# New buffers for the ReLU'd indexer scores in the sparse-attention score stage

A Trainium2 kernel in Tile, reviewed for correctness before it was run.

## The reference

~~~python
import math
import jax, jax.numpy as jnp
from jax import lax
import numpy as np
D_MODEL = 1024
BATCH = 1
SEQ = 512
DEPTH = 1
CHUNK = 64
SSD_EXPAND = 2
SSD_INNER = SSD_EXPAND * D_MODEL
SSD_HEADDIM = 64
SSD_HEADS = SSD_INNER // SSD_HEADDIM
SSD_GROUPS = 4
SSD_STATE = 128
SSD_CONV = 4
SSD_XBC = SSD_INNER + 2 * SSD_GROUPS * SSD_STATE
SSD_CHUNK = CHUNK
ATT_HEADS = 16
ATT_HEADDIM = 64
ATT_LATENT = 256
IDX_HEADS = 8
IDX_HEADDIM = 64
TOPK_MAX = 256
Q_BLOCK = 128
REL_BUCKETS = 32
REL_MAX_DIST = 128
D_FF = 2816
FFN_CONV = 3
DN_ALPHA = (2.0 * DEPTH) ** 0.25
DN_BETA = (8.0 * DEPTH) ** -0.25
LN_EPS = 1e-5
kernel_name = "hybrid_ssd_dsa_gated_deepnorm_block"
def _in_split_sizes():
    return (SSD_INNER, SSD_XBC, SSD_HEADS,
            ATT_HEADS * ATT_HEADDIM, ATT_LATENT, IDX_HEADS * IDX_HEADDIM, IDX_HEADDIM, IDX_HEADS,
            D_MODEL, D_MODEL)
def _split_points():
    pts, acc = [], 0
    for s in _in_split_sizes()[:-1]:
        acc += s
        pts.append(acc)
    return pts
def _layernorm(x, g, b):
    xf = x.astype(jnp.float32)
    mu = jnp.mean(xf, -1, keepdims=True)
    var = jnp.mean(jnp.square(xf - mu), -1, keepdims=True)
    return ((xf - mu) * lax.rsqrt(var + LN_EPS) * g + b).astype(x.dtype)
def _rmsnorm(x, g):
    xf = x.astype(jnp.float32)
    return (xf * lax.rsqrt(jnp.mean(xf * xf, -1, keepdims=True) + LN_EPS) * g).astype(x.dtype)
def _causal_dwconv(x, w, b):
    K, C = w.shape
    y = lax.conv_general_dilated(x, w[:, None, :].astype(x.dtype), window_strides=(1,),
                                 padding=[(K - 1, 0)], dimension_numbers=('NWC', 'WIO', 'NWC'),
                                 feature_group_count=C)
    return y + b
def _t5_bucket(rel):
    nb = REL_BUCKETS // 2
    max_exact = nb // 2
    bucket = jnp.where(rel > 0, nb, 0)
    n = jnp.abs(rel)
    nf = jnp.maximum(n, 1).astype(jnp.float32)
    large = max_exact + (jnp.log(nf / max_exact) / math.log(REL_MAX_DIST / max_exact)
                         * (nb - max_exact)).astype(jnp.int32)
    large = jnp.minimum(large, nb - 1)
    return bucket + jnp.where(n < max_exact, n, large)
def _ssd_scan(X, a, Bm, Cm):
    Bsz, L, H, P = X.shape
    nc = L // SSD_CHUNK
    E = H // SSD_GROUPS
    X = X.reshape(Bsz, nc, SSD_CHUNK, SSD_GROUPS, E, P)
    a = a.reshape(Bsz, nc, SSD_CHUNK, SSD_GROUPS, E).transpose(0, 3, 4, 1, 2)
    Bm = Bm.reshape(Bsz, nc, SSD_CHUNK, SSD_GROUPS, SSD_STATE)
    Cm = Cm.reshape(Bsz, nc, SSD_CHUNK, SSD_GROUPS, SSD_STATE)
    a_cum = jnp.cumsum(a.astype(jnp.float32), axis=-1)
    causal = jnp.tril(jnp.ones((SSD_CHUNK, SSD_CHUNK), dtype=bool))
    seg = a_cum[..., :, None] - a_cum[..., None, :]
    decay = jnp.exp(jnp.where(causal, seg, -jnp.inf))
    cb = jnp.einsum('bclgn,bcsgn->bgcls', Cm, Bm)
    y_diag = jnp.einsum('bgecls,bcsgep->bclgep', cb[:, :, None] * decay, X)
    decay_states = jnp.exp(a_cum[..., -1:] - a_cum).transpose(0, 3, 4, 1, 2)
    states = jnp.einsum('bclgn,bclgep->cbgepn', Bm, X * decay_states[..., None])
    chunk_decay = jnp.exp(a_cum[..., -1]).transpose(3, 0, 1, 2)
    def step(carry, inp):
        st, dec = inp
        return carry * dec[..., None, None] + st, carry
    init = jnp.zeros(states.shape[1:], states.dtype)
    _, prev = lax.scan(step, init, (states, chunk_decay))
    y_off = jnp.einsum('bclgn,cbgepn->bclgep', Cm, prev) * \
        jnp.exp(a_cum).transpose(0, 3, 4, 1, 2)[..., None]
    return (y_diag + y_off).reshape(Bsz, L, H, P)
def _ssd_branch(z, xbc, dt, conv_w, conv_b, dt_bias, A_log, D_skip, norm_g):
    Bsz, L, _ = z.shape
    xbc = jax.nn.silu(_causal_dwconv(xbc, conv_w, conv_b))
    xs, Bm, Cm = jnp.split(xbc, [SSD_INNER, SSD_INNER + SSD_GROUPS * SSD_STATE], axis=-1)
    xs = xs.reshape(Bsz, L, SSD_HEADS, SSD_HEADDIM)
    Bm = Bm.reshape(Bsz, L, SSD_GROUPS, SSD_STATE)
    Cm = Cm.reshape(Bsz, L, SSD_GROUPS, SSD_STATE)
    dt = jax.nn.softplus(dt.astype(jnp.float32) + dt_bias.astype(jnp.float32))
    A = -jnp.exp(A_log.astype(jnp.float32))
    y = _ssd_scan(xs * dt[..., None], dt * A, Bm, Cm)
    y = (y + xs * D_skip[:, None]).reshape(Bsz, L, SSD_INNER)
    v = (y * jax.nn.silu(z)).astype(jnp.float32).reshape(Bsz, L, SSD_GROUPS, SSD_INNER // SSD_GROUPS)
    v = v * lax.rsqrt(jnp.mean(v * v, -1, keepdims=True) + LN_EPS)
    return (v.reshape(Bsz, L, SSD_INNER) * norm_g).astype(z.dtype)
def _dsa_branch(q, ckv, q_idx, k_idx, w_idx, kv_norm_g, w_uk, w_uv, idxk_g, idxk_b, rel_bias):
    Bsz, L, _ = q.shape
    topk = min(TOPK_MAX, L // 4)
    nb = L // Q_BLOCK
    q = q.reshape(Bsz, L, ATT_HEADS, ATT_HEADDIM)
    ckv = _rmsnorm(ckv, kv_norm_g)
    q_lat = jnp.einsum('bthd,hcd->bthc', q, w_uk) * (ATT_HEADDIM ** -0.5)
    q_idx = q_idx.reshape(Bsz, L, IDX_HEADS, IDX_HEADDIM)
    k_idx = _layernorm(k_idx, idxk_g, idxk_b)
    w_idx = w_idx * (IDX_HEADS ** -0.5 * IDX_HEADDIM ** -0.5)
    pos = jnp.arange(L, dtype=jnp.int32)
    key_chunk = pos // CHUNK
    def blk(a):
        return a.reshape(Bsz, nb, Q_BLOCK, *a.shape[2:]).swapaxes(0, 1)
    def attend(inp):
        ql, qi, wi, qpos = inp
        qchunk = qpos // CHUNK
        s = jax.nn.relu(jnp.einsum('bthd,bsd->bths', qi, k_idx))
        score = jnp.einsum('bths,bth->bts', s, wi).astype(jnp.float32)
        admissible = key_chunk[None, :] <= qchunk[:, None]
        score = jnp.where(admissible[None], score, -jnp.inf)
        _, idx = lax.top_k(score, topk)
        valid = (idx // CHUNK) <= qchunk[None, :, None]
        kv = jax.vmap(lambda c, i: jnp.take(c, i, axis=0))(ckv, idx)
        logits = jnp.einsum('bthc,btkc->bthk', ql, kv).astype(jnp.float32)
        bias = jnp.take(rel_bias, _t5_bucket(idx - qpos[None, :, None]), axis=0)
        logits = logits + bias.astype(jnp.float32).transpose(0, 1, 3, 2)
        logits = jnp.where(valid[:, :, None, :], logits, -jnp.inf)
        p = jax.nn.softmax(logits, axis=-1).astype(kv.dtype)
        o_lat = jnp.einsum('bthk,btkc->bthc', p, kv)
        o = jnp.einsum('bthc,hcd->bthd', o_lat, w_uv)
        return o.reshape(o.shape[0], Q_BLOCK, ATT_HEADS * ATT_HEADDIM)
    out = lax.map(attend, (blk(q_lat), blk(q_idx), blk(w_idx), pos.reshape(nb, Q_BLOCK)))
    return out.swapaxes(0, 1).reshape(Bsz, L, ATT_HEADS * ATT_HEADDIM)
def _mixing(h, w_in, conv_w, conv_b, dt_bias, A_log, D_skip, ssd_norm_g,
            kv_norm_g, w_uk, w_uv, idxk_g, idxk_b, rel_bias, w_br_ssd, w_br_att, w_out):
    proj = h @ w_in
    z, xbc, dt, q, ckv, q_idx, k_idx, w_idx, g_ssd, g_att = jnp.split(proj, _split_points(), axis=-1)
    y_ssd = _ssd_branch(z, xbc, dt, conv_w, conv_b, dt_bias, A_log, D_skip, ssd_norm_g)
    y_att = _dsa_branch(q, ckv, q_idx, k_idx, w_idx, kv_norm_g, w_uk, w_uv, idxk_g, idxk_b, rel_bias)
    m = jax.nn.sigmoid(g_ssd) * (y_ssd @ w_br_ssd) + jax.nn.sigmoid(g_att) * (y_att @ w_br_att)
    return m @ w_out
def _conv_ffn(h, w_up, conv_w, conv_b, w_down):
    u = _causal_dwconv(h @ w_up, conv_w, conv_b)
    a, v = jnp.split(u, 2, axis=-1)
    return (jax.nn.silu(a) * v) @ w_down
def setup_inputs(seed: int = 0) -> dict:
    key = jax.random.key(seed)
    ks = iter(jax.random.split(key, 40))
    def nrm(shape, scale):
        return scale * jax.random.normal(next(ks), shape, jnp.float32)
    def gain(shape):
        return 1.0 + nrm(shape, 0.02)
    n_in = sum(_in_split_sizes())
    dt0 = jnp.exp(jax.random.uniform(next(ks), (DEPTH, SSD_HEADS), jnp.float32)
                  * (math.log(0.1) - math.log(0.001)) + math.log(0.001))
    dt_bias = dt0 + jnp.log(-jnp.expm1(-dt0))
    A_log = jnp.log(jax.random.uniform(next(ks), (DEPTH, SSD_HEADS), jnp.float32, 1.0, 16.0))
    return {
        "x": nrm((BATCH, SEQ, D_MODEL), 1.0),
        "ln_in_g": gain((D_MODEL,)),
        "ln_in_b": nrm((D_MODEL,), 0.02),
        "w_in": nrm((DEPTH, D_MODEL, n_in), D_MODEL ** -0.5),
        "ssd_conv_w": nrm((DEPTH, SSD_CONV, SSD_XBC), SSD_CONV ** -0.5),
        "ssd_conv_b": nrm((DEPTH, SSD_XBC), 0.01),
        "ssd_dt_bias": dt_bias,
        "ssd_A_log": A_log,
        "ssd_D": 1.0 + nrm((DEPTH, SSD_HEADS), 0.1),
        "ssd_norm_g": gain((DEPTH, SSD_INNER)),
        "att_kv_norm_g": gain((DEPTH, ATT_LATENT)),
        "att_w_uk": nrm((DEPTH, ATT_HEADS, ATT_LATENT, ATT_HEADDIM), ATT_LATENT ** -0.5),
        "att_w_uv": nrm((DEPTH, ATT_HEADS, ATT_LATENT, ATT_HEADDIM), ATT_LATENT ** -0.5 * DN_BETA),
        "idx_k_norm_g": gain((DEPTH, IDX_HEADDIM)),
        "idx_k_norm_b": nrm((DEPTH, IDX_HEADDIM), 0.02),
        "rel_bias": nrm((REL_BUCKETS, ATT_HEADS), 0.2),
        "w_br_ssd": nrm((DEPTH, SSD_INNER, D_MODEL), SSD_INNER ** -0.5 * DN_BETA),
        "w_br_att": nrm((DEPTH, ATT_HEADS * ATT_HEADDIM, D_MODEL), (ATT_HEADS * ATT_HEADDIM) ** -0.5 * DN_BETA),
        "w_out": nrm((DEPTH, D_MODEL, D_MODEL), D_MODEL ** -0.5 * DN_BETA),
        "ln1_g": gain((DEPTH, D_MODEL)),
        "ln1_b": nrm((DEPTH, D_MODEL), 0.02),
        "ffn_w_up": nrm((DEPTH, D_MODEL, 2 * D_FF), D_MODEL ** -0.5 * DN_BETA),
        "ffn_conv_w": nrm((DEPTH, FFN_CONV, 2 * D_FF), FFN_CONV ** -0.5),
        "ffn_conv_b": nrm((DEPTH, 2 * D_FF), 0.01),
        "ffn_w_down": nrm((DEPTH, D_FF, D_MODEL), D_FF ** -0.5 * DN_BETA),
        "ln2_g": gain((DEPTH, D_MODEL)),
        "ln2_b": nrm((DEPTH, D_MODEL), 0.02),
    }
def reference(x, ln_in_g, ln_in_b, w_in, ssd_conv_w, ssd_conv_b, ssd_dt_bias, ssd_A_log, ssd_D,
              ssd_norm_g, att_kv_norm_g, att_w_uk, att_w_uv, idx_k_norm_g, idx_k_norm_b, rel_bias,
              w_br_ssd, w_br_att, w_out, ln1_g, ln1_b, ffn_w_up, ffn_conv_w, ffn_conv_b, ffn_w_down,
              ln2_g, ln2_b):
    h = _layernorm(x, ln_in_g, ln_in_b)
    for l in range(DEPTH):
        mix = _mixing(h, w_in[l], ssd_conv_w[l], ssd_conv_b[l], ssd_dt_bias[l], ssd_A_log[l], ssd_D[l],
                      ssd_norm_g[l], att_kv_norm_g[l], att_w_uk[l], att_w_uv[l], idx_k_norm_g[l],
                      idx_k_norm_b[l], rel_bias, w_br_ssd[l], w_br_att[l], w_out[l])
        h = _layernorm(DN_ALPHA * h + mix.astype(h.dtype), ln1_g[l], ln1_b[l])
        f = _conv_ffn(h, ffn_w_up[l], ffn_conv_w[l], ffn_conv_b[l], ffn_w_down[l])
        h = _layernorm(DN_ALPHA * h + f.astype(h.dtype), ln2_g[l], ln2_b[l])
    return h.astype(x.dtype)
_drawn_inputs = setup_inputs
def setup_inputs(seed=0):
    import zlib
    import numpy as np
    out = dict(_drawn_inputs(seed))
    spreads = {}
    factors = {'ln_in_g': 2.928,
     'ln_in_b': 2.75,
     'ssd_conv_b': 64.0,
     'ssd_D': 45.784,
     'ssd_norm_g': 200.0,
     'att_kv_norm_g': 8.0,
     'att_w_uk': 4.399,
     'att_w_uv': 3.622,
     'idx_k_norm_g': 8.0,
     'idx_k_norm_b': 8.0,
     'rel_bias': 8.0,
     'w_br_att': 3.554,
     'ln1_g': 7.615,
     'ln1_b': 7.959,
     'ffn_conv_b': 21.964,
     'ln2_g': 22.033,
     'ln2_b': 22.066}
    for name, (base, spread) in spreads.items():
        noise = np.random.default_rng([zlib.crc32(name.encode()), seed]).standard_normal(out[name].shape)
        drawn = base * np.exp(spread * noise) if base else spread * noise
        out[name] = __import__('jax').numpy.asarray(drawn.astype(out[name].dtype))
    for name, factor in factors.items():
        out[name] = (out[name] * factor).astype(out[name].dtype)
    return out
~~~

## The kernel before

This version deadlocked:

~~~text
DeadlockException: Deadlock detected!
Tile Kl_4539 (needed by I-4545, InstMemset from kernel.py::752) is waiting for a slot of tag 'kl' of pool 'wk' (bufs=2); all of that tag's slots are held by Kl_3892, Kl_4313.
Tile G_1297 (needed by I-1298, InstDMACopy from kernel.py::561) is waiting for a slot of tag 'g4' of pool 'wk' (bufs=2); all of that tag's slots are held by G_1025, G_942.
Tile eaB_1299 (needed by I-1300, InstDMACopy from kernel.py::566) is waiting for a slot of tag 'e2' of pool 'wk' (bufs=2); all of that tag's slots are held by eaB_1027, eaB_944.
Tile whi_996 (needed by I-998, InstActivation from kernel.py::144) is waiting for a slot of tag 'whi' (without tag= or offset=, a tile's tag is its name) of pool 'whl' (bufs=3); all of that tag's slots are held by whi_799, whi_857, whi_924.
Tile rel_811 (needed by I-816, InstActivation from kernel.py::415) is waiting for a slot of tag 'y8' of pool 'wk' (bufs=2); all of that tag's slots are held by qi_382, qi_383.
Tile wraw_1282 (needed by I-1283, InstDMACopy from kernel.py::138) is waiting for a slot of tag 'wraw' (without tag= or offset=, a tile's tag is its name) of pool 'wrw' (bufs=4); all of that tag's slots are held by wraw_1067, wraw_1142, wraw_1203, wraw_994.
Tile ptr_835 (needed by I-836, InstMatmult from kernel.py::164) is waiting for a slot of tag 'tr' of pool 'ps' (bufs=2); all of that tag's slots are held by ptr_813, ptr_824.
[cut]
~~~

Parts that the change does not touch are left out, as marked.

~~~python
import itertools
import math
import numpy as np
import concourse.bass as bass
from concourse import mybir
from concourse._compat import with_exitstack
F32 = mybir.dt.float32
F32R = mybir.dt.float32r
AF = mybir.ActivationFunctionType
OP = mybir.AluOpType
PSUM = bass.MemoryType.PSUM
DRAM = bass.MemoryType.DRAM
P = 128
T = 512
NT = T // P
D = 1024
KD = D // P
NG = 4
NH = 32
FF = 2816
KF = FF // P
AH = 16
NP = AH // 2
EPS = 1e-5
ALPHA = 2.0 ** 0.25
BIG = 1e30
TOPK = 128
UW = 384
ATT_GATES = 2
SSD_GATES = 2
UNITS_A = [n / 18 for n in (0, 1, 1, 4, 2)]
UNITS_B = [n / 18 for n in (1, 2, 2, 5)]
PAD = 72
NOSYNC = mybir.DependencyInfo(mybir.DependencyClass.NoSync, mybir.DependencyReason.DATA)
VECS = [("ln_in_g", KD), ("ln_in_b", KD), ("kv_g", 2), ("conv_w", 96), ("conv_b", 24), ("norm_g", 16),
        ("ln1_g", KD), ("ln1_b", KD), ("ffn_w", 132), ("ffn_b", 44)]
ROWS = [("dt_bias", NH), ("A_log", NH), ("idx_g", 64), ("idx_b", 64), ("D", NH)]
# ... lines 38 to 52 left out
def block_kernel(ctx, tc, A, out):
    nc = tc.nc
    E = ctx.enter_context
    cst = E(tc.tile_pool(name="cst", bufs=1))
    sml = E(tc.tile_pool(name="sml", bufs=2))
    wrw = E(tc.tile_pool(name="wrw", bufs=4))
    whl = E(tc.tile_pool(name="whl", bufs=3))
    dram = E(tc.tile_pool(name="dram", bufs=1, space=DRAM))
    ps_ = E(tc.tile_pool(name="ps", bufs=1, space=PSUM))
    pad = E(tc.tile_pool(name="pad", bufs=1, side="right"))
    pad.tile([P, PAD], F32, name="pad")
    wk = E(tc.tile_pool(name="wk", bufs=1, side="right"))
    BUFS = {"k4": 2, "g4": 2, "xs": 8, "v": 6, "y8": 2, "m2": 11, "xd": 4, "cv": 3, "e2": 2, "tn": 4, "to": 2, "kl": 2}
    def wt(tag, shape, name, dtype=F32):
        return wk.tile(shape, dtype, name=name, tag=tag, bufs=BUFS[tag])
# ... lines 68 to 72 left out
    def ct(shape, name, dtype=F32):
        return cst.tile(shape, dtype, name=name, tag=name)
    def st(shape, name):
        return sml.tile(shape, F32, name=name, tag=name)
    def ps(tag, bufs=1):
        return ps_.tile([P, T], F32, name="p" + tag, tag=tag, bufs=bufs)
# ... lines 79 to 91 left out
    for i in range(NT):
        t = wt("k4" if i < 2 else "g4", [P, D], "x")
        nc.sync.dma_start(t, A["x"][tok(i)])
        xt.append(t)
    raws = [wrw.tile([P, D], F32, name="wraw", tag="wraw") for _ in range(4)]
# ... lines 97 to 133 left out
    def wload(src, ahead=400, dst=None):
        cols = src.shape[1]
        with tc.high_priority(offset=ahead):
            raw = wrw.tile([P, D], F32, name="wraw", tag="wraw")
            last_w[0] = nc.sync.dma_start(raw[:, :cols], src)
            if dst is None:
                hi = whl.tile([P, D], F32R, name="whi", tag="whi")
                lo = whl.tile([P, D], F32R, name="wlo", tag="wlo")
            else:
                hi, lo = dst
            nc.scalar.activation(hi[:, :cols], raw[:, :cols], AF.Copy)
# ... lines 145 to 147 left out
    def w_halves(name, s):
        with tc.high_priority(offset=400):
            raw = wrw.tile([P, D], F32, name="wraw", tag="wraw")
# ... lines 151 to 158 left out
    def pe(ins):
        if chain[0] and last_pe[0] is not None:
            tc.add_manual_dep(ins, last_pe[0].name, NOSYNC, reason="order")
# ... lines 162 to 205 left out
                yield
    def stack_parts(even, odd, p, scale, cols):
        for dst, b in ((even, 0), (odd, 64)):
            src = p[b:b + 64, cols]
            nc.scalar.activation(dst[b:b + 64], src, AF.Copy, scale=scale)
            nc.vector.scalar_tensor_tensor(dst[64 - b:P - b], src, scale, dst[b:b + 64].bitcast(F32),
                                           OP.mult, OP.subtract)
    htok_d = dram.tile([P, NT, D], F32, name="htok_d")
    ac_d = dram.tile([NH, T], F32, name="ac_d")
    ea_d = dram.tile([NH, T], F32, name="ea_d")
    rb_d = dram.tile([AH, UW], F32, name="rb_d")
    rs_d = dram.tile([AH, P, UW], F32, name="rs_d")
    ga_d = dram.tile([KD, P, T], F32, name="ga_d")
    ms_c = tc.tile_pool(name="mssd", bufs=1)
    mssd = ms_c.__enter__().tile([P, KD, T], F32, name="mssd")
    kp_c = tc.tile_pool(name="keep", bufs=1)
    kp = kp_c.__enter__()
    hhi = kp.tile([P, KD, T], F32R, name="hhi")
    hlo = kp.tile([P, KD, T], F32R, name="hlo")
    hT = [(hhi[:, k], hlo[:, k]) for k in range(KD)]
    maskt = [kp.tile([P, P * (i + 1)], F32, name=f"mask{i}", tag=f"mask{i}") for i in range(NT)]
    ckhi = kp.tile([P, 2, T], F32R, name="ckhi")
    cklo = kp.tile([P, 2, T], F32R, name="cklo")
    ckn = [(ckhi[:, k], cklo[:, k]) for k in range(2)]
    SH = [P, NT, NH]
    dt, dts, acT, cd = [kp.tile(SH, F32, name=n, tag=n) for n in ("dt", "dts", "acT", "cd")]
    m8 = kp.tile([P, 8], F32, name="m8")
    nc.scalar.activation(st([P, 1], "warm"), ones[:, :1], AF.Copy)
    line = {}
    def put(eng, i):
        if eng in line:
            tc.add_manual_dep(i.ins, line[eng].name, NOSYNC, reason="order")
        line[eng] = i.ins
        return i
    V, S, G = "vector", "scalar", "gpsimd"
    rss, mvs, nms = [], [], []
    for i, t in enumerate(xt):
        s = st([P, 2, 6], f"x_st{i}")
        for j in range(2):
            put(V, nc.vector.bn_stats(s[:, j], t[:, half_of(j)]))
        mv = st([P, 2], f"x_mv{i}")
        put(V, nc.vector.bn_aggr(mv, s))
        v, y, nm = st([P, 1], f"x_v{i}"), st([P, 1], f"x_y{i}"), st([P, 1], f"x_nm{i}")
        if i < 3:
            put(G, nc.gpsimd.tensor_scalar(v, mv[:, 1:2], 1.0, EPS, OP.mult, OP.add))
        else:
            put(V, nc.vector.tensor_scalar(v, mv[:, 1:2], 1.0, EPS, OP.mult, OP.add))
        last_pow[0] = put(G, nc.gpsimd.tensor_tensor(y, v, mhalf[:, :1], OP.pow))
        if i < 3:
            put(G, nc.gpsimd.tensor_scalar(nm, mv[:, 0:1], y, -1.0, OP.mult, OP.mult))
        mvs.append(mv), rss.append(y), nms.append(nm)
    whls = [[whl.tile([P, D], F32R, name=n, tag=n) for n in ("whi", "wlo")] for _ in range(2)]
    y8s = [flat(wt("y8", [P, 4, T], "wq", F32R)) for _ in range(2)]
    wq = [whls[0]] + [[y[:, half_of2(j)] for y in y8s] for j in range(2)] + [whls[1]]
    def small(t, ks=slice(0, KD)):
        return t.rearrange("p (k m) -> p k m", m=P)[:, ks, :104]
    def w_hi(j, ks=slice(0, KD)):
        a, b = (small(t, ks) if j == 0 else t for t in (wq[j][0], raws[j]))
        put(S, nc.scalar.activation(a, b, AF.Copy))
    def w_lo(j):
        a, b, c = (small(t) if j == 0 else t for t in (wq[j][1], raws[j], wq[j][0]))
        put(V, nc.vector.tensor_tensor(a, b, c.bitcast(F32), OP.subtract))
    chain[0] = True
    trs = [acc_tile() for _ in range(3)] + [tr_tile() for _ in range(2)] + [ps(t) for t in "abc"]
    def warm(n):
        for _ in range(n):
            mm(trs[7][:, 3 * P:], ones, ones, start=True, stop=True)
    warm(20)
    for i, t in enumerate(xt):
        if i < 3:
            put(S, nc.scalar.activation(t, t, AF.Identity, bias=nms[i], scale=rss[i]))
        else:
            for j in range(2):
                x_ = t[:, half_of(j)]
                put(V, nc.vector.tensor_scalar(x_, x_, mvs[i][:, 0:1], rss[i], OP.subtract, OP.mult))
        for k in range(KD):
            mm_t(trs[k][:, tok(i)], t[:, tok(k)], ident)
        if i < 2:
            warm(2)
        nc.sync.dma_start(htok_d[:, i], t)
    hfs = {}
    def evict(k):
        hfs[k] = wt("v", [P, T], "hf")
        g_, b_ = vec["ln_in_g"][:, k:k + 1], vec["ln_in_b"][:, k:k + 1]
        if k in (1, 3, 5):
            put(S, nc.scalar.activation(hfs[k], trs[k], AF.Identity, bias=b_, scale=g_))
        else:
            put(V, nc.vector.tensor_scalar(hfs[k], trs[k], g_, b_, OP.mult, OP.add))
    def h_hi(k):
        put(S, nc.scalar.activation(hhi[:, k], hfs[k], AF.Copy))
    def h_lo(k):
        put(V, nc.vector.tensor_tensor(hlo[:, k], hfs[k], hhi[:, k].bitcast(F32), OP.subtract))
    w_hi(0, slice(0, 4))
    for k in range(2):
        evict(k)
    h_hi(0)
    evict(2)
    h_lo(0)
    h_hi(1)
    h_lo(1)
    w_hi(1)
    h_hi(2)
    evict(4)
    h_lo(2)
    evict(3)
    h_hi(3)
    evict(6)
    h_lo(3)
    w_hi(0, slice(4, KD))
    w_lo(0)
    h_hi(4)
    h_lo(4)
    w_hi(2)
    evict(5)
    evict(7)
    for k in (5, 6, 7):
        h_hi(k)
        h_lo(k)
    w_hi(3)
    for j in range(1, 4):
        w_lo(j)
    accs = [acc_tile() for _ in range(3)]
    hTq = [(a[:, P:], b[:, P:]) for a, b in hT]
    TQ = T - P
    first = [(accs[0][:104], wq[0], 104, hT), (accs[1][:, :TQ], wq[1], P, hTq), (accs[2][:, :TQ], wq[2], P, hTq)]
    def his(j, *ks):
        p, w, m, r = first[j]
        for k in ks:
            for x_ in r[k]:
                mm(p, w[0][:, k * P:k * P + m], x_, start=k == 0 and x_ is r[k][0], stop=False)
    def los(j, *ks):
        p, w, m, r = first[j]
        for k in ks:
            mm(p, w[1][:, k * P:k * P + m], r[k][0], start=False, stop=k == KD - 1)
    his(0, 0, 1)
    his(1, 0, 1)
    for k in (2, 3):
        his(0, k)
        his(1, k)
    los(0, 0, 1, 2, 3)
    his(0, 4)
    his(1, 4)
    his(2, 0, 1, 2)
    his(0, 5)
    his(1, 5)
    his(2, 3, 4, 5)
    for k in (6, 7):
        for j in range(3):
            his(j, k)
    los(0, 4, 5, 6, 7)
    los(1, *range(KD))
    los(2, *range(KD))
    chain[0] = False
    for b in range(2):
        hs = slice(b * 64, (b + 1) * 64)
        nc.vector.tensor_copy(Dv[hs], row["D"][hs].rearrange("p (q b) -> p b q", b=2)[:, b])
    smallT = wt("m2", [104, T], "smallT")
    nc.scalar.activation(smallT, accs[0][:104], AF.Copy)
    qis = [wt("y8", [P, 4, T - P], "qi", F32R) for _ in range(2)]
    qi = [qis[h // 4][:, h % 4] for h in range(8)]
    for j in range(2):
        stack_parts(qi[2 * j], qi[2 * j + 1], accs[1 + j], 1.0, slice(0, TQ))
    for j in range(2, 4):
        p = any_tile("abc")
        proj(p[:, :TQ], wq[3] if j == 2 else w_("w_qi", j), hTq)
        stack_parts(qi[2 * j], qi[2 * j + 1], p, 1.0, slice(0, TQ))
    smt = wt("xs", [P, NT, 104], "smt")
    tr = v3(tr_tile(), NT, 104)
    for i in range(NT):
        nc.tensor.transpose(tr[:, i], smallT[:, tok(i)], ident[:104, :104])
    nc.vector.tensor_copy(smt, tr)
    sp1 = wt("m2", [P, T], "sp1")
    wi = sp1[:, 160:192].rearrange("p (a b) -> p a b", a=NT)
    nc.vector.tensor_scalar(wi, smt[:, :, 96:104], 8.0 ** -0.5 * 64.0 ** -0.5, None, OP.mult)
    ikey = [None, None]
    def index_keys():
        mv4 = sp1[:, 192:200].rearrange("p (a b) -> p a b", a=NT)
        for i in range(NT):
            s = st([P, 6], "kst")
            nc.vector.bn_stats(s, smt[:, i, :64])
            nc.vector.bn_aggr(mv4[:, i], s)
        rs4 = rsqrt_small(mv4[:, :, 1], 1.0, EPS, NT)
        kn = wt("xs", [P, NT, 2, 64], "kn")
        for i in range(NT):
            nc.vector.tensor_scalar(kn[:, i, 0], smt[:, i, :64], mv4[:, i, 0:1], rs4[:, i:i + 1],
                                    OP.subtract, OP.mult)
        K4 = [P, NT, 64]
        nc.vector.tensor_tensor(kn[:, :, 0], kn[:, :, 0], row["idx_g"][:, None, :].to_broadcast(K4), OP.mult)
        nc.vector.tensor_tensor(kn[:, :, 1], kn[:, :, 0], row["idx_b"][:, None, :].to_broadcast(K4), OP.add)
        nc.vector.tensor_copy(kn[:, :, 0], kn[:, :, 1])
        khi, klo = [wt("xs", [P, T], n, F32R) for n in ("khi", "klo")]
        ikey[:] = khi, klo
        tr = tr_tile()
        for i in range(NT):
            nc.tensor.transpose(tr[:, tok(i)], kn[:, i].rearrange("p a b -> p (a b)"), ident)
        split(khi, klo, tr)
    def scores():
        khi, klo = ikey
        nc.vector.memset(maskt[0], 0.0)
        nc.vector.memset(maskt[0][:64, 64:], BIG)
        rels = [wt("y8", [P, 4, T], "rel") for _ in range(2)]
        for i in range(1, NT):
            K = P * (i + 1)
            S = maskt[i]
            for h in range(8):
                p = tr_tile()
                mm(p[:, :K], qi[h][:, tok(i - 1)], khi[:, :K], start=True, stop=False)
                mm(p[:, :K], qi[h][:, tok(i - 1)], klo[:, :K], start=False, stop=True)
                r = rels[h // 4][:, h % 4]
                nc.scalar.activation(r[:, :K], p[:, :K], AF.Relu)
                if h == 0:
                    nc.vector.tensor_scalar(S, r[:, :K], wi[:, i, 0:1], None, OP.mult)
                else:
                    nc.vector.scalar_tensor_tensor(S, r[:, :K], wi[:, i, h:h + 1], S, OP.mult, OP.add)
                if h == 7:
                    nc.vector.memset(S[:64, K - 64:], -3.0e38)
                yield
    def decays():
        dt4 = wt("m2", [P, 4, NT, NH], "dt4")
        u, e, s, s2 = [dt4[:, c] for c in range(4)]
        a = sp1[:, :NT * NH].rearrange("p (a b) -> p a b", a=NT)
        nc.vector.tensor_tensor(u, smt[:, :, 64:96], row["dt_bias"][:, None, :].to_broadcast(SH), OP.add)
        nc.vector.scalar_tensor_tensor(e, u, -1.0, u, OP.mult, OP.max)
        nc.scalar.activation(e, e, AF.Exp, scale=-1.0)
        nc.vector.tensor_scalar(s, e, 2.0, None, OP.add)
        nc.vector.reciprocal(s, s)
        nc.vector.tensor_tensor(s, s, e, OP.mult)
        nc.vector.tensor_tensor(s2, s, s, OP.mult)
        nc.vector.tensor_scalar(e, s2, 1.0 / 15.0, None, OP.mult)
        for c in (13, 11, 9, 7, 5, 3):
            nc.vector.scalar_tensor_tensor(e, e, 1.0 / c, s2, OP.add, OP.mult)
        nc.vector.scalar_tensor_tensor(e, e, 1.0, s, OP.add, OP.mult)
        nc.vector.tensor_scalar(u, u, 0.0, None, OP.max)
        nc.vector.scalar_tensor_tensor(dt, e, 2.0, u, OP.mult, OP.add)
        eA = sp1[:, 128:160]
        with tc.issue_after(last_pow[0].ins):
            nc.gpsimd.tensor_tensor(eA, e_t, row["A_log"], OP.pow)
        nc.vector.scalar_tensor_tensor(a, dt, -1.0, eA[:, None, :].to_broadcast(SH), OP.mult, OP.mult)
        ar = wt("m2", [NH, T], "ar")
        p = ps("c")
        for c in range(NT):
            nc.tensor.matmul(p[:NH, tok(c)], a[:, c], upper, start=True, stop=True)
        nc.scalar.activation(ar, p[:NH], AF.Copy)
        nc.sync.dma_start(ac_d, ar)
        ear = wt("m2", [NH, T], "ear")
        nc.scalar.activation(ear, ar, AF.Exp)
        nc.sync.dma_start(ea_d, ear)
        p = ps("c")
        for c in range(NT):
            nc.tensor.transpose(p[:, c * NH:(c + 1) * NH], ar[:, tok(c)], ident[:NH, :NH])
        nc.vector.tensor_copy(flat(acT), p[:, :NT * NH])
        p = ps("c")
        nc.tensor.matmul(p[:, :NT * NH], lastrow, flat(acT), start=True, stop=True)
        nc.scalar.activation(flat(cd), p[:, :NT * NH], AF.Exp)
        nc.vector.tensor_tensor(flat(u), p[:, :NT * NH], flat(acT), OP.subtract)
        nc.scalar.activation(u, u, AF.Exp)
        nc.vector.tensor_tensor(dts, dt, u, OP.mult)
    def latents():
        ck = [wt("xs", [P, T], "ck") for _ in range(2)]
        cks = [wt("m2", [P, T], "cks") for _ in range(2)]
        for j in range(2):
            p = proj_h(w_("w_ckv", j))
            nc.scalar.activation(ck[j], p, AF.Copy)
            nc.scalar.activation(cks[j], p, AF.Square)
        rb = rms_bcast(rms_root(cks, 256))
        for j in range(2):
            nc.vector.scalar_tensor_tensor(ck[j], ck[j], vec["kv_g"][:, j:j + 1], rb, OP.mult, OP.mult)
            split(ckhi[:, j], cklo[:, j], ck[j])
    def select(i, after):
        S = maskt[i]
        for r in range(TOPK // 8):
            if r == 0:
                with tc.issue_after(after.ins):
                    nc.vector.max(out=m8, in_=S)
            else:
                nc.vector.max(out=m8, in_=S)
            nc.vector.match_replace(out=S, in_to_replace=m8, in_values=S, imm_value=-3.4e38)
        nc.vector.tensor_scalar(S, S, -3.2e38, BIG, OP.is_ge, OP.mult)
    cwb = ct([P, 120], "cwb")
    nc.vector.tensor_scalar(cwb, pvec[:, voff["conv_w"].start:voff["conv_b"].stop], 0.5, None, OP.mult)
    ngh = ct([P, 16], "ngh")
    nc.vector.tensor_scalar(ngh, vec["norm_g"], 0.5, None, OP.mult)
    def conv_silu(dst, p, c):
        y = wt("cv", [P, T], "cv")
        nc.scalar.activation(y, p, AF.Identity, bias=cwb[:, 96 + c:97 + c], scale=cwb[:, 72 + c:73 + c])
        for k in (2, 1, 0):
            d = 3 - k
            nc.vector.scalar_tensor_tensor(y[:, d:], p[:, :T - d], cwb[:, 24 * k + c:24 * k + c + 1],
                                           y[:, d:], OP.mult, OP.add)
        nc.scalar.activation(dst, y, AF.Tanh)
        nc.vector.scalar_tensor_tensor(dst, dst, 1.0, y, OP.add, OP.mult)
    def in_b(g):
        bc = wt("k4", [P, 2, T], "bc")
        sins[g] = {"BT": bc[:, 0], "CT": bc[:, 1], "xs": [], "core": [], "v": []}
        p = acc_tile()
        yield from steps(p, w_("w_xbc", 16 + g), hT)
        conv_silu(bc[:, 0], p, 16 + g)
        yield
    def in_c(g):
        p = acc_tile()
        yield from steps(p, w_("w_xbc", 20 + g), hT)
        conv_silu(sins[g]["CT"], p, 20 + g)
        yield
    def in_x(g, j):
        p = acc_tile()
        yield from steps(p, w_("w_xbc", 4 * g + j), hT)
        xj = wt("xs", [P, T], "xs")
        conv_silu(xj, p, 4 * g + j)
        sins[g]["xs"].append(xj)
        yield
    def in_z(g, j):
        p = acc_tile()
        yield from steps(p, w_("w_z", 4 * g + j), hT)
        zs = wt("m2", [P, T], "zs")
        nc.scalar.activation(zs, p, AF.Tanh, scale=0.5)
        nc.vector.scalar_tensor_tensor(zs, zs, 1.0, p, OP.add, OP.mult)
        sins[g]["z", j] = zs
        ssd_gate(g, j)
        yield
    def out_br(g, s):
        w = w_("w_br_ssd", 4 * g + s)
        for j in range(2):
            n = 2 * s + j
            p = acc_tile()
            yield from steps(p, w, sins[g]["y"], off=T * j)
            if g == 0:
                nc.scalar.activation(mssd[:, n], p, AF.Copy)
            else:
                nc.vector.tensor_tensor(mssd[:, n], mssd[:, n], p, OP.add)
            yield
    def out_ga(n):
        p = acc_tile()
        yield from steps(p, w_("w_ga", n), hT)
        sg = wt("m2", [P, T], "sga")
        nc.scalar.activation(sg, p, AF.Tanh, scale=0.5)
        nc.sync.dma_start(ga_d[n], sg)
        yield
    def ssd_b(g):
        tr = v3(tr_tile())
        for c in range(NT):
            mm_t(tr[:, c], sins[g]["BT"][:, tok(c)], ident)
        bt = sins[g]["bt"] = wt("m2", [P, NT, P], "bt")
        nc.scalar.activation(bt, tr, AF.Copy)
    def ssd_cb(g):
        s_ = sins[g]
        tr = v3(tr_tile())
        for c in range(NT):
            mm(tr[:, c], s_["BT"][:, tok(c)], s_["CT"][:, tok(c)], start=True, stop=True)
        cbm = s_["cbm"] = wt("m2", [P, NT, P], "cbm")
        nc.vector.tensor_tensor(cbm, tr, upper[:, None, :].to_broadcast([P, NT, P]), OP.mult)
    def ssd_x(g, j):
        s_ = sins[g]
        x_ = s_["xs"][j]
        h0 = 2 * (4 * g + j)
        G = wt("g4", [P, 2, NT, P], "G")
        nc.sync.dma_start(G.rearrange("p a c l -> p a (c l)"),
                          bass.AP(tensor=ac_d.tensor, offset=ac_d.offset + h0 * T,
                                  ap=[[0, P], [T, 2], [1, T]]))
        eaB = wt("e2", [P, T], "eaB")
        for b in range(2):
            nc.sync.dma_start(eaB[b * 64:(b + 1) * 64], bcast(ea_d[h0 + b:h0 + b + 1, :], T, 64))
        tr = v3(tr_tile())
        for c in range(NT):
            mm_t(tr[:, c], x_[:, tok(c)], ident)
        X4, X3 = [P, NT, 2, 64], [P, NT - 1, 2, 64]
        xd = wt("xd", X4, "xd")
        xdd = wt("xd", X3, "xdd")
        tr4 = tr.rearrange("p c (h d) -> p c h d", h=2)
        hs2 = slice(h0, h0 + 2)
        nc.vector.tensor_tensor(xdd, tr4[:, :NT - 1], dts[:, :NT - 1, hs2, None].to_broadcast(X3), OP.mult)
        nc.vector.tensor_tensor(xd, tr4, dt[:, :, hs2, None].to_broadcast(X4), OP.mult)
        s_["core", j] = [xd, xdd, G, eaB, None]
    def ssd_g(g, j, n):
        G = sins[g]["core", j][2]
        h, c0 = n // 2, n % 2 * 2
        q = 2 * (4 * g + j) + h
        for c in range(c0, c0 + 2):
            nc.scalar.activation(G[:, h, c], G[:, h, c], AF.Relu, bias=acT[:, c, q:q + 1], scale=-1.0)
        if n == 3:
            nc.scalar.activation(G, G, AF.Exp, scale=-1.0)
    def ssd_gm(g, j):
        G = sins[g]["core", j][2]
        nc.vector.tensor_tensor(G, G, sins[g]["cbm"][:, None].to_broadcast([P, 2, NT, P]), OP.mult)
    def ssd_s(g, j, bank):
        s_ = sins[g]
        xd, xdd, G, eaB, _ = s_["core", j]
        h0 = 2 * (4 * g + j)
        sp = v3(ps(bank), NT - 1)
        for c in range(NT - 1):
            mm(sp[:, c], s_["bt"][:, c], xdd[:, c].rearrange("p h d -> p (h d)"), start=True, stop=True)
        pv = wt("m2", [P, NT - 1, P], "pv")
        nc.scalar.activation(pv[:, 0], sp[:, 0], AF.Copy)
        for c in range(1, NT - 1):
            for h in range(2):
                hs = slice(h * 64, (h + 1) * 64)
                nc.vector.scalar_tensor_tensor(pv[:, c, hs], pv[:, c - 1, hs],
                                               cd[:, c, h0 + h:h0 + h + 1], sp[:, c, hs],
                                               OP.mult, OP.add)
        s_["core", j][4] = pv
    def ssd_y(g, j, bank):
        s_ = sins[g]
        xd, xdd, G, eaB, pv = s_["core", j]
        yo = ps(bank)
        for c in range(1, NT):
            mm(yo[:, tok(c)], pv[:, c - 1], s_["CT"][:, tok(c)], start=True, stop=True)
        nc.vector.tensor_tensor(eaB[:, P:], yo[:, P:], eaB[:, P:], OP.mult)
    def ssd_d(g, js):
        s_ = sins[g]
        yds = [ps(t) for t in "ca"]
# ... lines 615 to 627 left out
    def ssd_gate(g, j):
# ... lines 629 to 633 left out
        if "ssum" not in s_:
            s_["ssum"] = wt("m2", [P, T], "ssum")
            nc.scalar.activation(s_["ssum"], v, AF.Square)
        else:
            sq = wt("m2", [P, T], "sq")
            nc.scalar.activation(sq, v, AF.Square)
            nc.gpsimd.tensor_tensor(s_["ssum"], s_["ssum"], sq, OP.add)
    AT = (2, 6, 13, 18, 28, 32, 40)
    def ssd_root(g):
        sins[g]["r"] = rms_root([sins[g]["ssum"]], 4 * T)
    def ssd_norm(g):
        vs = sins[g]["v"]
        rb = rms_bcast(sins[g]["r"])
        yhi = wt("y8", [P, 4, T], "yhi", F32R)
        ylo = wt("y8", [P, 4, T], "ylo", F32R)
        for j in range(4):
            q = 4 * g + j
# ... lines 651 to 715 left out
    for g in (1, 2):
        run([in_x(g, 3), in_z(g, 0), in_b(g + 1), in_z(g, 1), out_br(g - 1, 0), out_br(g - 1, 1), in_c(g + 1)],
            pair(g, 0, AT, [(1, ssd_cb, 1), (18, t5_load), (46, t5_rows)] if g == 1 else ()))
        run([in_x(g + 1, 0), in_z(g, 2), out_br(g - 1, 2), in_x(g + 1, 1), in_z(g, 3), out_br(g - 1, 3),
             in_x(g + 1, 2)], pair(g, 2, AT, [(11, ssd_b, g + 1), (21, ssd_cb, g + 1), (42, pin)]))
# ... lines 721 to 725 left out
    V = {}
# ... lines 727 to 740 left out
    def pair_in(r, res):
# ... lines 742 to 746 left out
        Kh = wt("k4", [P, 2, T], "Kh", F32R)
        Kl = [wt(t, [P, T], "Kl", F32R) for t in ("e2", "kl")]
        for hh, b in ((0, 0), (1, 64)):
            hs, os_ = slice(b, b + 64), slice(64 - b, P - b)
# ... lines 751 to 757 left out
        Q = wt("g4", [P, 2, T], "Q", F32R)
# ... lines 759 to 761 left out
    def gate_steps(n, att):
        w = w_("w_ga" if att else "w_gs", n)
        p = acc_tile()
        yield from steps(p, w, hT)
        sg = wt("m2", [P, T], "sgs")
        nc.scalar.activation(sg, p, AF.Tanh, scale=0.5)
        if att:
            nc.sync.dma_start(ga_d[n], sg)
        else:
            nc.vector.scalar_tensor_tensor(mssd[:, n], sg, 1.0, mssd[:, n], OP.add, OP.mult)
        yield
    class Head:
# ... lines 774 to 782 left out
        def exp(self, i):
            Q, Kh, Kl = self.qk
            hh = self.hh
            K = P * (i + 1)
# ... lines 787 to 799 left out
            nc.vector.tensor_tensor_reduce(l[:, f:K], p[:, f:K], tm[:, :K - f], scale=1.0,
                                           scalar=self.mf[:, ic] if f else 3.0e38,
                                           op0=OP.add, op1=OP.min, accum_out=self.mn[:, ic])
            nc.scalar.activation(l[:, :K], l[:, :K], AF.Exp, bias=self.mn[:, ic], scale=-1.0,
                                 accum_out=self.sm[:, ic])
        def transpose(self, i):
            if i == 0:
                self.pt = wt("y8", [P, 3, T], "pt")
                self.rc = st([P, NT], "rc")
                nc.vector.reciprocal(self.rc, self.sm)
            K = P * (i + 1)
# ... lines 811 to 819 left out
    def pair_out(r, PT):
        o = ps("c")
        n, hb = divmod(2 * r, 8)
        for j in range(NT):
            for hh in (1, 0):
                hs = slice(hh * 64, (hh + 1) * 64)
                rhs = PT[hh][:, j, j * P:] if j < 3 else PT[hh][:, 1, :P]
                with tc.high_priority(offset=400):
                    mm(o[hs, j * P:], V[j, n][:, (hb + hh) * 64:(hb + hh + 1) * 64], rhs,
# ... lines 829 to 853 left out
    for h in range(AH + 1):
        r, hh = divmod(h, 2)
        if hh == 0:
            drain(work)
            qkv, nxt = nxt, []
            parts = [pair_in(r + 1, nxt)] if r < NP - 1 else []
            if r < NP:
                parts.append(gate_steps(r, False))
# ... lines 862 to 883 left out
    chain[0] = False
    h1 = [wt("k4" if i < 2 else "g4", [P, D], "h1") for i in range(NT)]
    lir = {(n, j): wt("m2" if j else "e2", [P, T], "li" + n) for j in range(2) for n in "gb"}
    with tc.issue_after(last_w[0].ins):
        for (n, j), t in lir.items():
# ... lines 889 to 891 left out
    for i in range(NT):
        for j in range(2):
            t = h1[i][:, half_of(j)]
            nc.gpsimd.tensor_tensor(t, t, lir["g", j], OP.mult)
            nc.gpsimd.tensor_tensor(t, t, lir["b", j], OP.add)
    mlos = [wt("y8", [P, 4, T], "mlo", F32R) for _ in range(2)]
    mT = []
    for n in range(KD):
# ... lines 900 to 913 left out
    KR, KW = 2, 5
    h1p = E(tc.tile_pool(name="h1T", bufs=1, reuse_waits="tile"))
    h1hi, h1lo = [h1p.tile([P, KD, T], F32R, name=n, tag=n) for n in ("h1hi", "h1lo")]
    h1T = [(h1hi[:, k], h1lo[:, k]) for k in range(KD)]
    wo_c = tc.tile_pool(name="wout", bufs=1, reuse_waits="tile")
# ... lines 919 to 926 left out
    for k in range(KR, KW):
        d = [wop.tile([P, D], F32R, name=f"wo{k}{j}", tag=f"wo{k}{j}") for j in range(2)]
# ... lines 929 to 935 left out
    for i in range(NT):
# ... lines 937 to 942 left out
        for j in range(2):
            t = h1[i][:, half_of(j)]
            if j == 1 and i < NT - 1:
                nc.vector.tensor_scalar(t, t, mv[:, 0:1], rs, OP.subtract, OP.mult)
                nc.gpsimd.tensor_tensor(t, t, l1r["g", j], OP.mult)
                nc.gpsimd.tensor_tensor(t, t, l1r["b", j], OP.add)
            else:
                nc.vector.scalar_tensor_tensor(t, t, mv[:, 0:1], l1r["g", j], OP.subtract, OP.mult)
                nc.vector.scalar_tensor_tensor(t, t, rs, l1r["b", j], OP.mult, OP.add)
# ... lines 952 to 957 left out
    NL = 15
    fp = E(tc.tile_pool(name="f", bufs=1, reuse_waits="tile"))
    f8 = {}
    def f_tile(c):
        if c < NL:
            return fp.tile([P, T], F32R, name=f"f{c}", tag=f"f{c}")
# ... lines 964 to 970 left out
        if c % 4 == 0:
            f8[c // 4] = wt("y8", [P, 4, T], "fy", F32R)
        return f8[c // 4][:, c % 4]
    fw, fb = vec["ffn_w"], vec["ffn_b"]
# ... lines 975 to 997 left out
    for s in range(3, 2 * KF + 1):
# ... lines 999 to 1001 left out
        if s < 2 * KF:
            p = acc_tile() if s % 2 else any_tile("abc")
            proj(p, w_("w_up", s), h1T)
            pend.append(p)
    KL = 4
# ... lines 1007 to 1020 left out
    def finish(i):
        mv, rs = ends[i]
        for h in range(2):
            t = h1[i][:, half_of(h)]
            if i == NT - 2 and h == 1:
# ... lines 1026 to 1030 left out
                with tc.issue_after(last_pow[0].ins):
                    nc.gpsimd.tensor_tensor(t, t, l2r["b", h], OP.add)
            else:
                nc.vector.scalar_tensor_tensor(t, t, mv[:, 0:1], l2r["g", h], OP.subtract, OP.mult)
                nc.vector.scalar_tensor_tensor(t, t, rs, l2r["b", h], OP.mult, OP.add)
# ... lines 1036 to 1046 left out
def _tiles(w):
    K, N = w.shape
# ... lines 1049 to 1052 left out
_THR = [1, 2, 3, 4, 5, 6, 7, 8, 12, 16, 23, 32, 46, 64, 91]
def _layout(inp):
# ... lines 1055 to 1058 left out
    A = {"x": i["x"][0], "w_qi": _tiles(qi), "w_ckv": _tiles(ckv), "w_xbc": _tiles(xbc), "w_z": _tiles(z),
# ... lines 1060 to 1084 left out
    A["rel_bias"] = i["rel_bias"]
    rel = np.arange(UW) - 255
    n = np.abs(rel)
    b = (n[:, None] >= np.array(_THR)[None]).sum(1) + np.where(rel > 0, 16, 0)
    A["t5_onehot"] = (np.arange(32)[:, None] == b[None]).astype(np.float32)
    return A
def kernel(**inputs):
# ... lines 1092 to 1096 left out
    for name, a in _layout(inputs).items():
        a = np.ascontiguousarray(a)
        arrays[f"in_{name}_dram"] = a
        args[name] = nc.dram_tensor(f"in_{name}_dram", a.shape, mybir.dt.from_np(a.dtype),
                                    kind="ExternalInput").ap()
    out = nc.dram_tensor("out_0_dram", (T, D), F32, kind="ExternalOutput").ap()
# ... lines 1103 to 1107 left out
~~~

## The change

The indexer's per-head ReLU results used to live in two large four-head tiles of tag `y8`, the tag whose two slots the stacked index queries already occupy. The change gives each head its own `[P, T]` tile, taken just before its `Relu`. Query blocks 1 and 2 draw from tag `v`, which is idle between the input norm and the SSD outputs, and block 3 draws from `kl`, which is idle until attention starts. The score arithmetic stays the same, and no tag grows.

~~~diff
--- before.py
+++ after.py
@@ -402,17 +402,16 @@
     def scores():
         khi, klo = ikey
         nc.vector.memset(maskt[0], 0.0)
         nc.vector.memset(maskt[0][:64, 64:], BIG)
-        rels = [wt("y8", [P, 4, T], "rel") for _ in range(2)]
         for i in range(1, NT):
             K = P * (i + 1)
             S = maskt[i]
             for h in range(8):
                 p = tr_tile()
                 mm(p[:, :K], qi[h][:, tok(i - 1)], khi[:, :K], start=True, stop=False)
                 mm(p[:, :K], qi[h][:, tok(i - 1)], klo[:, :K], start=False, stop=True)
-                r = rels[h // 4][:, h % 4]
+                r = wt("kl" if i == 3 else "v", [P, T], "rel")
                 nc.scalar.activation(r[:, :K], p[:, :K], AF.Relu)
                 if h == 0:
                     nc.vector.tensor_scalar(S, r[:, :K], wi[:, i, 0:1], None, OP.mult)
                 else:
~~~

## The check

The check is the build for the chip, then a run in the instruction-level simulator with its race detector on. The run must end, and the outputs must be finite and agree with the reference within bounds. The ways it can end:

A. it passes
B. a data race: two accesses to the same memory (SBUF, PSUM or DRAM) that nothing orders, a PSUM bank conflict among them
C. a semaphore race: a wait that different increments can meet, or an increment or clear that is not ordered with a wait and can change what the wait sees
D. deadlock or hang: instructions wait on each other for ever, whether the build finds the cycle, the simulator stops, or the run times out
E. NaN or inf turns up in an output or on the way
F. wrong values: finite, but they differ from the reference by more than the check allows
G. a read of memory that was never written or still holds another tile's data, or an access out of bounds
H. the build refuses the kernel: no space, an operand or instruction that the hardware rules do not allow, or a check of the builder such as low-precision accumulation
I. the chip stops the program with an error

## The review, before the run

**The old stall.** `qis` holds both `y8` slots (`"y8": 2`). Every score matmul, down to the last head of block 3, reads `qi[h][:, tok(i - 1)]`. The old `rels` asked for two more `y8` slots before those reads, so neither side could move. The message agrees: `rel_811` waits on `qi_382, qi_383`. `ptr_835` waits on `ptr_813` and `ptr_824`, whose reader is that blocked `Relu`.

The `whi`, `wraw`, `G` and `eaB` waits fit a PE stream ordered behind `ptr_835`. The Kl wait belongs to the third attention pair, far later in the code. No second root shows in the printed lines, but the list is cut.

**Tag `v`, 6 slots.** In code order it serves 8 `hf` tiles, then 16 rels (two blocks of 8 heads), then the SSD `v` tiles. Each `hf` is last read in `h_lo`, before `scores` starts.
- A rel is written by one `Relu` and read by one VectorE op in the same trip, so no earlier rel is live in code order when the next is requested.
- Interleaving with group 0's `v` tiles is also survivable. Four of them held until `ssd_norm` still leave two slots.
- Tile numbers suggest about four score steps per projection: `whi` 799, 857, 924, 996. Blocks 1 and 2 would then end near 1067. `G_942` and `G_1025` mark the first `ssd_x` calls, so the SSD `v` tiles probably come later.

**Tag `kl`, 2 slots.** Eight rels of block 3 come first, then the Kl tiles. The Kl memset is ready early and did run ahead in the failing build (`Kl_3892` and `Kl_4313` held slots). First writes within a tag follow code order, so it now waits for the rels. They free the slots without needing any Kl. Two slots rotate `Relu` against the accumulate; that may cost time but cannot close a cycle.

**Tag `y8` afterwards.** `qi` is released after the last score matmul, and `yhi`/`ylo` of `ssd_norm(0)` come next. Twenty-four score steps end near tile 1203 if that rate of four per projection holds. `G_1297`, apparently the third pair of group 0, is later than 1203, and the norm follows that. So the norm's `y8` request does not appear to precede the end of the scores.

**Ordering of data.** `Relu` writes `r[:, :K]`; `tensor_scalar` or `scalar_tensor_tensor` reads the same `r[:, :K]`. Tile tracks that pair, and the write-after-read on slot reuse. The accumulate into `S` is on VectorE in head order, and the final `memset(S[:64, K - 64:], -3.0e38)` overlaps the same tile, so it follows.

**PSUM.** `tr_tile()` still has two buffers and is freed by `Relu`. K is 256, 384 and 512, so at most 512 fp32, one bank, which is the limit the Trainium skill gives on "PSUM — Partial Sum Buffer". The two matmuls open with `start=True` and close with `stop=True`.

**Shapes and dtypes.** A rel is `[P, T]` F32, 2 KiB per partition, the size of `hf` in `v` and of the F32R `Kl` in `kl`. No tag's maximum grows, and `y8` stays sized by its other users. The rel never feeds a matmul, so F32 is right.

**Unwritten bytes.** Only `:K` is written and only `:K` is read. A later Kl tile does not rely on old slot contents.

**Numerics.** Operands, scales and order are unchanged. Block 0 needs no scores: `maskt[0]` is set by memset and at most 128 keys are admissible there, equal to `TOPK`.

**Least trust.** The driver that interleaves `scores()` with group 0 lies in omitted lines. `khi` and `klo` hold two `xs` slots through the scores. The old build never got past this point, so a later over-subscription would first appear now. The visible attention tags (`k4`, `g4`, `e2`, `kl` at two each) fit two pairs in flight.

Chances: A 0.67, B 0.03, C 0.01, D 0.15, E 0.01, F 0.05, G 0.03, H 0.04, I 0.01.

Forecast: A

## The result

The version passed the check.

## Why

**The cycle that is gone.** In code order, `qis` takes both `y8` slots before `scores()`, and the old `rels` asked for two more at its start. The old deadlock text shows `rel_811` waiting for `y8`, held by `qi_382` and `qi_383`, with the write at `kernel.py::415`. Counting from `def scores():` at line 402, line 415 is the `Relu`.

The numbers fit the first trip. Two rels are 811 and 812, `ptr_813` is the first score PSUM tile, 814 and 815 are its matmuls, and I-816 is the `Relu` of block 1, head 0.

A `qi` slot is released only after its last reader. That reader is a block 3 matmul, `mm(p[:, :K], qi[h][:, tok(i - 1)], khi[:, :K], ...)` or its `klo` partner. The waiter stood before the holder's last read, and every later score needs a PSUM slot that a blocked `Relu` had to free. Nothing in the new loop asks for `y8`, so that edge no longer exists.

**The new slots come back within the trip.** `r = wt("kl" if i == 3 else "v", [P, T], "rel")` is written by one `Relu` and read by one VectorE instruction a few lines on. No rel outlives its head, so no rel's slot is held for a later head's work. Tile orders the read after the write, and the next write to the slot after that read.

**Tag `kl`: first-write order carries it.** Eight rels of block 3 precede every `kl` tile of `pair_in` in the code. In the old build, Kl tiles already held both slots while block 1, head 0 was stuck, so the scheduler does run that work far ahead.

Tiles of one tag are first written in code order, so Kl now stands behind the rels. If the `kl` requests of attention had come first in the code, block 3 would have waited for tiles that attention holds, while attention needs the masks the scores produce. That variant is not run.

**Tag `v`: six slots.** The `hf` tiles are last read in `h_lo`, before `scores()`. By the text of the change, the next users are the SSD outputs; their requests for the tag are in left-out lines. The pass shows that the mix of 16 rels and those tiles resolves; the lines that interleave them are left out.

**Values.** Only `:K` of a rel is written and only `:K` is read, so unwritten bytes are never touched. The mask accumulation keeps its order, since each step after head 0 reads and writes `S`. Shape and dtype fit both tags without growing a slot.

**What decides.** The two versions differ only in where the rels live. One deadlocks and the other passes. So the `whi`, `wraw`, `G`, `eaB` and `kl` waits in the old text contained no separate cycle that survives this change.

**What stays open.** The runs do not say whether `v` alone would have served block 3, nor whether `kl` alone would have served all three blocks; neither was run. They also do not show what the two-slot rotation in `kl` costs in time.

## On a chip

No chip run is shown, and neither the kernel's speed nor its accuracy on silicon follows from the pass. The chained VectorE accumulation into `S` is one place that relies on generated waits: the Trainium skill page "VectorE: DVE Perf Modes" reports stale same-engine reads measured on trn2 when no semaphore stands between writer and reader.

## The review in hindsight

The forecast was right. The deciding step was to find the last reader of `qi` in block 3 and set it against the first write of a rel in block 1, then to check that each new rel dies within its own trip. The `kl` paragraph rested on the right rule: first writes within a tag follow code order, so the early Kl memset moves behind the rels.

Two flaws are real. The review says `ptr_813` and `ptr_824` have "that blocked `Relu`" as their reader. I-816 reads only the tile of its own trip, `ptr_813`; `ptr_824` must wait on another instruction. If that tile is head 1's, its `Relu` writes the same `rels[0]` and was blocked for the same reason, but this was not counted out.

The estimates "Blocks 1 and 2 would then end near 1067" and "Twenty-four score steps end near tile 1203" extrapolate from `whi` and `wraw` numbers with an estimated rate of four steps per projection. They support a guess about the left-out driver and close nothing, though the review hedged with "probably" and "does not appear".

Keeping 0.15 on deadlock was reasonable, because the old build never got past the stall and its message was cut.

## What to carry to other kernels

When a tile moves to another tag to break a slot deadlock, list every tile of the new tag in code order and find each one's last reader. Check that earlier holders die without needing the new tile, that the new tile dies without needing a later user of the tag, and that neither holds only through a wait on another tag or on PSUM. A long list of waits can stem from one cycle: place each waiter and holder in code order, and start with the pair where the waiter stands before the holder's last read. Shortening a buffer's life to one loop trip, as here, lets a tag with few slots serve many trips.
